# A change to a kernel

A Trainium2 kernel in Tile. Each change is traced through the code before it is run; then its result is given, and at the end why.

## The inputs

From the reference program:

~~~python
D_MODEL = 1024
BATCH = 1
SEQ = 512
DEPTH = 1
N_HEADS = 8
HEAD_DIM = 64
V_DIM = 2 * HEAD_DIM
ROPE_THETA = 10000.0
Q_BLOCK = 128
SSM_GROUP = 16
SSM_GROUPS = 32
SSM_WIDTH = SSM_GROUP * SSM_GROUPS
SSM_STATE = 64
DT_MIN = 0.001
DT_MAX = 0.1
D_FF = 2816
CONV_WIDTH = 3
EPS = 1e-6
QK_COLS = N_HEADS * 2 * HEAD_DIM
V_COLS = N_HEADS * V_DIM
GATE_COLS = 2 * D_MODEL
IN_COLS = 2 * QK_COLS + V_COLS + SSM_WIDTH + GATE_COLS
DEPTH_2 = 4
N_MIXERS = 4
N_CONV_LAYERS = (DEPTH_2 + 3) // 4
N_HGRN_LAYERS = (DEPTH_2 + 2) // 4
N_MLSTM_LAYERS = (DEPTH_2 + 1) // 4
N_SB_LAYERS = DEPTH_2 // 4
FFN_CONV = 3
CONV_WIDTH_2 = 31
HGRN_EXPAND = 128
HGRN_HEADS = D_MODEL // HGRN_EXPAND
HGRN_FDIM = HGRN_HEADS * HGRN_EXPAND
HGRN_VDIM = D_MODEL // HGRN_HEADS
HGRN_CHUNK = 32
MLSTM_INNER = 2 * D_MODEL
MLSTM_HEADS = 4
MLSTM_HDIM = MLSTM_INNER // MLSTM_HEADS
MLSTM_CONV = 4
MLSTM_QKV_BLOCK = 4
MLSTM_CHUNK = 64
SB_HEADS = 16
SB_HDIM = D_MODEL // SB_HEADS
SB_BLOCK = 128
def setup_inputs(seed=0):
    out = dict(first_inputs(seed))
    for name, value in second_inputs(seed + 1).items():
        if name != "x":
            out[name + "_2"] = value
    return out
def setup_inputs(seed=0):
    import zlib
    import numpy as np
    out = dict(_drawn_inputs(seed))
    spreads = {}
    factors = {'norm1_gain': 2.815,
     'q_norm_gain': 4.584,
     'k_norm_gain': 5.821,
     'lambda_q1': 32.119,
     'lambda_k2': 2.94,
     'subln_gain': 5.109,
     'ssm_a_re': 64.0,
     'ssm_a_im': 33.424,
     'ssm_log_dt': 200.0,
     'ssm_b_re': 47.256,
     'ssm_b_im': 47.584,
     'ssm_c_re': 47.488,
     'ssm_c_im': 47.208,
     'b_glu': 8.0,
     'norm2_gain': 3.805,
     'conv_b': 3.812,
     'ffn_conv_b_2': 6.234,
     'cc_b_pw1_2': 61.062,
     'cc_dw_b_2': 29.696,
     'cc_ln_g_2': 22.457,
     'cc_ln_b_2': 52.91,
     'cc_b_pw2_2': 12.086,
     'hg_lb_logits_2': 8.0,
     'hg_norm_g_2': 8.0,
     'ml_conv_b_2': 8.0,
     'ml_w_gates_2': 6.153,
     'ml_norm_g_2': 7.46,
     'ml_skip_2': 8.0}
    for name, (base, spread) in spreads.items():
        noise = np.random.default_rng([zlib.crc32(name.encode()), seed]).standard_normal(out[name].shape)
        drawn = base * np.exp(spread * noise) if base else spread * noise
        out[name] = jnp.asarray(drawn.astype(out[name].dtype))
    for name, factor in factors.items():
        out[name] = (out[name] * factor).astype(out[name].dtype)
    return out
~~~

## The kernel

This version passes the check below. Parts that the changes do not touch are left out, as marked.

~~~python
import math
from contextlib import ExitStack
from itertools import islice
import concourse.bass as bass
import concourse.tile as tile
import numpy as np
from concourse import mybir
F32 = mybir.dt.float32
F32R = mybir.dt.float32r
U8 = mybir.dt.uint8
AF = mybir.ActivationFunctionType
ALU = mybir.AluOpType
AX = mybir.AxisListType.X
PSUM = bass.MemoryType.PSUM
P = 128
T = 512
D = 1024
FF = 2816
# ... lines 19 to 21 left out
NEG = -1e30
NW = 4
NS = 47
NMIX = 10
HOLDS = (0, 0), (0, 0), (0, 8)
ZSILU = 4
ZEARLY = 20
POOLK = (3, 6)
SIG = 5
CONVS = ((8, 9),) * 5 + ((12, 6),) * 3
GSTEPS = (6, 2, 2, 6)
RSTEPS = (4, 6, 6)
FULL = ((0, 512),)
HALF = ((0, 256), (256, 256))
def const_arrays():
    p = np.arange(P)
    cols = {}
    cols["ident"] = np.eye(P)
    cols["s32"] = (p[:, None] % 32 == np.arange(32)[None, :])
    cols["quad"] = (p[:, None] // 4 == np.arange(32)[None, :])
    cols["mask_ts"] = np.where(p[None, :] > p[:, None], NEG, 0.0)
    cols["mask_st"] = np.where(p[:, None] > p[None, :], NEG, 0.0)
    cols["mask_sst"] = np.where(p[:, None] >= p[None, :], NEG, 0.0)
# ... lines 45 to 51 stand in the diff
        fold[4 + m, 1, :, m] = fold[12 + m, 1, :, m] = 1.0
    cols["fold"] = fold.reshape(P, 256)
    j, i, u = np.meshgrid(p // 32, np.arange(4), np.arange(4), indexing="ij")
    cols["span"] = (1.0 * ((i > j) & (u > j) & (u < i)) - 1.0 * ((i == j) & (u == j))).reshape(P, 16)
    inv = (1.0 / (10000.0 ** (np.arange(0, 64, 2, dtype=np.float32) / np.float32(64)))).astype(np.float32)
    ang = (np.arange(T, dtype=np.float32)[:, None] * inv[None, :]).astype(np.float32)
    c = np.cos(ang.astype(np.float64)).reshape(4, P, 32).transpose(1, 0, 2)
    s = np.sin(ang.astype(np.float64)).reshape(4, P, 32).transpose(1, 0, 2)
    cols["cos"] = c.reshape(P, 128)
    cols["sin"] = s.reshape(P, 128)
    off, where, parts = 0, {}, []
    for n, a in cols.items():
        a = np.asarray(a, np.float32)
        where[n] = (off, a.shape[1])
        off += a.shape[1]
        parts.append(a)
    return np.ascontiguousarray(np.concatenate(parts, 1)), where
class Ring:
    def __init__(self, tiles):
        self.t, self.i = tiles, 0
    def __call__(self):
        t = self.t[self.i % len(self.t)]
        self.i += 1
        return t
class Kern:
    def __init__(self, ctx, tc, a, consts, where):
# ... lines 78 to 84 left out
        self.banks = [psum.tile([P, T], F32, name=f"bank{i}") for i in range(8)]
        self.set_banks(mm=(0, 1, 2, 3), ax=(4, 5, 6, 7))
        keep = lambda n, dt=F32, w=T: self.const.tile([P, w], dt, name=n)
        many = lambda n, c, dt=F32, w=T: Ring([keep(f"{n}{i}", dt, w) for i in range(c)])
        self.raw = many("raw", 2, F32, 2048)
        self.wh, self.wl = many("wh", NW, F32R, 1024), many("wl", NW, F32R, 1024)
        self.rings = {"hf": many("hf", 6), "sq": many("sq", 2), "mix": many("mix", NMIX)}
        for n in ("vs", "qs", "m2", "var", "y0", "nb"):
            self.rings[n] = many(n, 1)
        self.rings["M"], self.rings["lnc"] = many("M", 2, F32, 48), many("lnc", 2, F32, 32)
        self.invx, self.matr = keep("invx", F32, P), keep("matr", F32R, 256)
        self.rings["edge"] = many("edge", 4, F32, 4)
        self.rings["st"] = many("st", 6, F32, 48)
        self.rings["vrow"] = many("vrow", 1)
        self.rings["cld"] = many("cld", 1, F32, 256)
        self.rings["R"] = many("R", 1, F32, 192)
        self.rings["vl"], self.rings["vm"] = many("vl", 2, F32, 256), many("vm", 2, F32, 296)
        mix = self.rings["mix"].t
        self.rings["ffn"], self.rings["am"], self.rings["acc"] = Ring(mix[:6]), Ring(mix[6:9]), Ring(mix[9:])
        self.temps = Ring(self.rings["mix"].t + self.rings["hf"].t)
        self.consts, self.where = consts, where
        n_p = sum(where[k][1] for k in ("ident", "s32", "quad"))
# ... lines 107 to 109 left out
        self.ident = self.c["ident"]
# ... lines 111 to 119 left out
    def set_banks(self, **names):
        self.bank = {k: Ring([self.banks[i] for i in v]) for k, v in names.items()}
    def cload(self, *names):
        o = self.where[names[0]][0]
        n = sum(self.where[k][1] for k in names)
        t = self.rings["cld"]()[:, 0:n]
        self.nc.sync.dma_start(out=t, in_=self.consts[:, o:o + n])
        return t
    def masks(self):
        if self.maskr is not None:
            return
        self.maskr = self.const.tile([P, 3, P], F32R, name="maskr")
        for i, m in enumerate(("mask_ts", "mask_st", "mask_sst")):
            self.nc.gpsimd.tensor_copy(out=self.maskr[:, i, :], in_=self.cload(m))
        self.identr = self.const.tile([P, P], F32R, name="identr")
        self.nc.gpsimd.tensor_copy(out=self.identr, in_=self.ident)
    def slot(self, name, dt=F32):
        return self.sp.tile([P, T], dt, tag="s", bufs=NS, name=name)
    def tmp(self, name="mix"):
        return self.rings[name]()
# ... lines 140 to 147 left out
    def col(self, shape, name, dt=F32):
        self.uid += 1
        n = int(np.prod(shape[1:]))
# ... lines 151 to 158 left out
    def psm(self):
        return self.bank["mm"]()
    def psa(self):
        return self.bank["ax"]()
    def vecs(self, aps, ring="vm"):
        nc = self.nc
        total = sum(ap.shape[0] for ap in aps)
        V = self.tmp(ring)[:, 0:total]
# ... lines 167 to 176 left out
        for b in range(0, total, T):
            n = min(T, total - b)
            rows = self.tmp("vrow").rearrange("p (a f) -> p a f", f=P)
            if n % P:
                nc.gpsimd.memset(rows[:, n // P, :], 0.0)
            for o, m, ap in todo:
                if b <= o < b + T:
                    o2 = o - b
                    nc.sync.dma_start(out=rows[o2 % P:o2 % P + m, o2 // P, :], in_=ap)
            ps = self.psa()
            for t in range((n + P - 1) // P):
                nc.tensor.transpose(out=ps[:, t * P:(t + 1) * P], in_=rows[:, t, :], identity=self.ident)
            nc.scalar.copy(out=V[:, b:b + n], in_=ps[:, :n])
        return outs
    def wload(self, w, k0, kt, c0, ncol, tok, eng):
# ... lines 192 to 194 left out
        nc.sync.dma_start(out=rv, in_=w[k0 * P:(k0 + kt) * P, c0:c0 + ncol].rearrange("(k p) n -> p k n", p=P))
        res = []
        n = ncol if tok else P if kt > 4 else 2 * P
        for i in range(kt // 4 if tok else ncol // n):
            src = rv[:, 4 * i:4 * i + 4, :] if tok else rv[:, :, i * n:(i + 1) * n]
            h, l = (t[:, :src.shape[1] * n].rearrange("p (k n) -> p k n", n=n) for t in (self.wh(), self.wl()))
            nc.scalar.copy(out=h, in_=src)
            eng.tensor_tensor(out=l, in0=src, in1=h, op=ALU.subtract)
            res += [(h, l)] if tok else [(h[:, :, c:c + P], l[:, :, c:c + P]) for c in range(0, n, P)]
        return res
    def split(self, src, hi, lo, eng="act"):
        nc = self.nc
        if eng == "act":
            nc.scalar.copy(out=hi, in_=src)
        else:
            nc.vector.tensor_copy(out=hi, in_=src)
        nc.vector.tensor_tensor(out=lo, in0=src, in1=hi, op=ALU.subtract)
    def mm3(self, out, wh, wl, xh, xl, start, stop):
        mm = self.nc.tensor.matmul
        i = mm(out=out, lhsT=wh, rhs=xh, start=start, stop=False)
        if self.mark is not None:
            self.after(i, self.mark)
        mm(out=out, lhsT=wl, rhs=xh, start=False, stop=False)
        return mm(out=out, lhsT=wh, rhs=xl, start=False, stop=stop)
    def wblock(self, w, kts, c0, ncol=256, tok=False, eng=None):
        res, k0 = [], 0
        for kt in kts:
            res.append((k0, kt, self.wload(w, k0, kt, c0, ncol, tok, eng or self.nc.vector)))
            k0 += kt
        return res
    def feat(self, blk, j, xh, xl, parts=FULL):
        n = sum(b[1] for b in blk)
        res = []
        for o, w in parts:
            ps = self.psm()[:, 0:w]
            c = slice(o, o + w)
            for k0, kt, tiles in blk:
                wh, wl = tiles[j]
                for k in range(kt):
                    self.mm3(ps, wh[:, k, :], wl[:, k, :], xh[k0 + k][:, c], xl[k0 + k][:, c],
# ... lines 235 to 237 left out
    def tok(self, blk, xh, xl):
        _, kt, tiles = blk[0]
        mm = self.nc.tensor.matmul
        for half in range(2):
            ps = self.psm().rearrange("p (t n) -> p t n", n=256)
            for t in range(2):
                tt = slice((2 * half + t) * P, (2 * half + t + 1) * P)
# ... lines 245 to 251 left out
        ps = self.psm()
        for k0, kt, tiles in blk:
# ... lines 254 to 260 left out
    def tok_steps(self, blk, xh, xl, use):
        _, kt, tiles = blk[0]
        mm = self.nc.tensor.matmul
        for half in range(2):
            ps = self.psm().rearrange("p (t n) -> p t n", n=256)
            for t in range(2):
                tt = slice((2 * half + t) * P, (2 * half + t + 1) * P)
# ... lines 268 to 276 left out
    def act(self, dst, parts, func=AF.Copy, **kw):
        for ps, o, w in parts:
# ... lines 279 to 286 left out
        mm = nc.tensor.matmul
# ... lines 288 to 331 left out
    def ln_scale(self, o, w, X, pool=POOLK):
# ... lines 333 to 335 left out
        m2, var = (self.tmp(n)[:, o:o + w] for n in ("m2", "var"))
        nc.scalar.activation(out=m2, in_=pm, func=AF.Square)
        def sub(k):
# ... lines 339 to 405 left out
    def load_back(self, tiles=range(8)):
# ... lines 407 to 409 left out
    def load_x(self, src, between=None):
# ... lines 411 to 413 left out
        for o, w in HALF:
# ... lines 415 to 424 left out
            for k in range(8):
                ps = self.psa()
                for t in range(2):
                    nc.tensor.transpose(out=ps[:, t * P:(t + 1) * P], in_=xt[t][k // 4][:, k % 4 * P:(k % 4 + 1) * P],
                                        identity=self.ident)
# ... lines 430 to 433 left out
    def store_x(self, dst):
        nc = self.nc
        for t in range(4):
            for h in range(2):
                ps = self.psa()
                for k in range(4):
                    nc.tensor.transpose(out=ps[:, k * P:(k + 1) * P], in_=self.X[h * 4 + k][:, t * P:(t + 1) * P],
                                        identity=self.ident)
# ... lines 442 to 447 left out
    def finish(self, dst, g, b):
        nc = self.nc
        mix = self.rings["mix"].t
        G, B = mix[6:8], mix[8:10]
        for rows, v in ((G, g), (B, b)):
# ... lines 453 to 456 left out
        xs, sums = {}, self.col([P, 4, 2, 2], "sums")
        def out(t, h):
            ps = self.psa()
            for k in range(4):
                nc.tensor.transpose(out=ps[:, k * P:(k + 1) * P], in_=self.X[h * 4 + k][:, t * P:(t + 1) * P],
                                    identity=self.ident)
# ... lines 463 to 469 left out
            m, m2, var, y, z = st[:, 0:2], st[:, 2:3], st[:, 3:4], st[:, 4:5], st[:, 5:6]
# ... lines 471 to 482 left out
    def silu_c(self, c_row):
        v, = self.vecs([c_row])
        self.cs = self.col([P, 8], "cs")
        nc, cs = self.nc, self.cs
# ... lines 487 to 490 left out
        self.exps.append(nc.scalar.activation(out=cs, in_=cs, func=AF.Exp))
        nc.vector.tensor_tensor(out=cs, in0=cs, in1=v, op=ALU.mult)
    def adaln(self, w, brow):
        nc = self.nc
        R = self.tmp("R")
        for blk in range(12):
# ... lines 497 to 503 left out
            tr = self.tmp("am")
# ... lines 505 to 508 left out
        ps = self.psa()
        Rv = R.rearrange("p (j r) -> p r j", r=4)
        for r in range(4):
            nc.tensor.matmul(out=ps[32 * r:32 * r + 32, :48], lhsT=self.c["s32"], rhs=Rv[:, r, :], start=True,
                             stop=True)
# ... lines 514 to 532 left out
        for ps, o, w in parts:
# ... lines 534 to 557 left out
    def conv_taps(self, part, w, b, j, width, dst, edge=None):
        nc = self.nc
        ps, o, n = part
        n1 = width - 1
        col = lambda s: w[:, n1 - s, j:j + 1]
        self.act(dst, [part], AF.Identity, scale=col(0), bias=b[:, j:j + 1])
# ... lines 564 to 572 left out
    def ffn(self, w_up, cw, cb, w_down, gate, stats=True, steps=None, emit=None, out=None):
        nc = self.nc
        hid = {}
        def up(jb):
            bg = self.wblock(w_up, [8], jb * 256)
            bv = self.wblock(w_up, [8], FF + jb * 256)
            halves = jb == 0
            dst = [self.tmp("ffn") for _ in range(4)]
# ... lines 581 to 598 left out
        def dn(k0, k1, last):
            xh, xl = ([hid[k][i] for k in range(k0, k1)] for i in range(2))
            wd = w_down[k0 * P:k1 * P, :]
            for nb in range(4):
                blk = self.wblock(wd, [k1 - k0], nb * 256)
                if last and nb == 2 and (stats or out is not None):
                    b2 = self.wblock(wd, [k1 - k0], 768)
                    if out is not None:
                        def use(i, part):
                            self.add_res(4 + i, [part], gate)
                            if i == 3:
                                for t in range(part[1] // P, (part[1] + part[2]) // P):
# ... lines 611 to 615 left out
                for jj in range(2):
                    n = nb * 2 + jj
                    self.add_res(n, self.feat(blk, jj, xh, xl), gate)
                    if last:
                        if emit is not None:
                            emit(n)
                        if out is not None and n == 3:
# ... lines 623 to 636 left out
        if steps is not None:
# ... lines 638 to 640 left out
    def proj_res(self, w, xh, xl, gate, mean=True, early=False):
        self.stats_begin(mean=mean)
        for n0 in (0, 4):
            b0, b1 = (self.wblock(w, [8], (n0 + i) * P) for i in (0, 2))
            tiles = [(b, jj) for b in (b0, b1) for jj in range(2)]
            if n0:
                self.down4(tiles, xh, xl, gate)
                break
            ts = [self.stat_tile(self.X[i]) for i in range(4)]
            def use(i, part):
                self.add_res(i, [part], gate)
                self.stat(*ts[i], part[1:])
            self.feats(tiles, xh, xl, use, early)
def weave(*gens):
    n = max(c for _, c in gens)
    done = [0] * len(gens)
    for i in range(n):
        for x, (g, c) in enumerate(gens):
# ... lines 659 to 661 left out
    for g, _ in gens:
        for _ in g:
            pass
def rope_tables(K, gain, name, scale):
# ... lines 666 to 668 left out
    AB = K.slot("AB" + name).rearrange("p (a t i) -> p a t i", a=2, i=64)
    A, B = AB[:, 0], AB[:, 1]
    cs = K.cload("cos", "sin").rearrange("p (a t i) -> p a t i", a=2, i=32)
    cos, sin = cs[:, 0], cs[:, 1]
    nc.gpsimd.tensor_scalar(out=g, in0=g, scalar1=scale, scalar2=None, op0=ALU.mult)
    lo, hi = slice(0, 32), slice(32, 64)
    bc = lambda x: x.unsqueeze(1).to_broadcast([P, 4, 32])
    nc.gpsimd.tensor_tensor(out=A[:, :, lo], in0=cos, in1=bc(g[:, lo]), op=ALU.mult)
    nc.gpsimd.tensor_tensor(out=A[:, :, hi], in0=cos, in1=bc(g[:, hi]), op=ALU.mult)
    nc.gpsimd.tensor_tensor(out=B[:, :, hi], in0=sin, in1=bc(g[:, lo]), op=ALU.mult)
    nc.gpsimd.tensor_scalar(out=g[:, hi], in0=g[:, hi], scalar1=-1.0, scalar2=None, op0=ALU.mult)
    nc.gpsimd.tensor_tensor(out=B[:, :, lo], in0=sin, in1=bc(g[:, hi]), op=ALU.mult)
    return A, B
def qk_heads(K, blk, tabs, name, out):
    nc = K.nc
    A, B = tabs
    rot = []
    for half, ps in enumerate(K.tok(blk, K.Hh, K.Hl)):
        q, m1, m2 = K.tmp("pair"), K.tmp("rot"), K.tmp("pair")
        flat = ps.rearrange("p t n -> p (t n)")
        nc.scalar.activation(out=m2, in_=flat, func=AF.Square)
        nc.scalar.copy(out=q, in_=flat)
        st = K.tmp("st")
        ms, y, z = st[:, 0:8], st[:, 8:16], st[:, 16:24]
        nc.vector.tensor_reduce(out=ms, in_=m2.rearrange("p (a i) -> p a i", i=64), axis=AX, op=ALU.add)
# ... lines 694 to 696 left out
        nc.vector.tensor_tensor(out=q3, in0=q3, in1=rs.unsqueeze(2).to_broadcast([P, 8, 64]), op=ALU.mult)
        q4, m14, m24 = (x.rearrange("p (t c i) -> p t c i", t=2, i=64) for x in (q, m1, m2))
        tt = slice(2 * half, 2 * half + 2)
        lo, hi = slice(0, 32), slice(32, 64)
        for dst, src, tab in ((m24[:, :, :, lo], q4[:, :, :, hi], B[:, tt, lo]),
                              (m24[:, :, :, hi], q4[:, :, :, lo], B[:, tt, hi])):
            nc.gpsimd.tensor_tensor(out=dst, in0=src, in1=tab.unsqueeze(2).to_broadcast([P, 2, 4, 32]), op=ALU.mult)
        nc.vector.tensor_tensor(out=m14, in0=q4, in1=A[:, tt, :].unsqueeze(2).to_broadcast([P, 2, 4, 64]),
                                op=ALU.mult)
        nc.vector.tensor_tensor(out=m1, in0=m1, in1=m2, op=ALU.add)
        rot.append(m1)
        yield
    for hh in range(2):
        pT = K.psm()
        for t in range(4):
            r = rot[t // 2][:, (t % 2) * 256 + hh * P:(t % 2) * 256 + (hh + 1) * P]
            nc.tensor.transpose(out=pT[:, t * P:(t + 1) * P], in_=r, identity=K.ident)
        x = K.slot(name + "T")
        nc.scalar.copy(out=x, in_=pT)
        out.append(x)
    yield
def lam_cols(K):
    nc, a = K.nc, K.a
    t = K.col([P, 4, 64], "lam")
    for i, n in enumerate(("lambda_q1", "lambda_k1", "lambda_q2", "lambda_k2")):
# ... lines 722 to 728 left out
    nc.vector.tensor_tensor(out=n, in0=s[:, 1:2], in1=s[:, 0:1], op=ALU.subtract)
    nc.vector.tensor_scalar(out=n, in0=n, scalar1=-0.2, scalar2=None, op0=ALU.add)
    return n
def diff_head(K, q, k, v, nlam, gcol, inv, dst):
    nc = K.nc
    mm = nc.tensor.matmul
    po = K.bank["po"]()
    for t in range(4):
        n = (t + 1) * P
        tt = slice(t * P, n)
        st = K.tmp("st")
        nm, sm = st[:, 0:2], st[:, 2:4]
        if t < 2:
            ps, pr = K.psa(), K.tmp("head")
            ps, pr = [ps[:, 0:n], ps[:, n:2 * n]], [pr[:, 0:n], pr[:, n:2 * n]]
        else:
            ps, pr = [K.psa()[:, 0:n] for _ in range(2)], [K.tmp("head")[:, 0:n] for _ in range(2)]
        for c in range(2):
            r = slice(c * 64, c * 64 + 64)
            mm(out=ps[c], lhsT=q[r, tt], rhs=k[r, :n], start=True, stop=False)
            mm(out=ps[c][:, tt], lhsT=K.identr, rhs=K.maskr[:, 0, :], start=False, stop=True)
            nc.vector.tensor_reduce(out=nm[:, c:c + 1], in_=ps[c], axis=AX, op=ALU.max, negate=True)
            nc.scalar.activation(out=pr[c], in_=ps[c], func=AF.Exp, bias=nm[:, c:c + 1],
# ... lines 752 to 754 left out
        nc.scalar.activation(out=pr[0], in_=pr[0], func=AF.Copy, scale=sm[:, 0:1])
        nc.vector.scalar_tensor_tensor(out=pr[0], in0=pr[1], scalar=sm[:, 1:2], in1=pr[0], op0=ALU.mult, op1=ALU.add)
        pT = K.psa()
        for s in range(t + 1):
            nc.tensor.transpose(out=pT[:, s * P:(s + 1) * P], in_=pr[0][:, s * P:(s + 1) * P], identity=K.ident)
        aT = K.tmp("head")
        nc.scalar.copy(out=aT[:, :n], in_=pT[:, :n])
        for s in range(t + 1):
            mm(out=po[:, tt], lhsT=v[:, s, :], rhs=aT[:, s * P:(s + 1) * P], start=s == 0, stop=s == t)
        if t < 3:
            yield
    sq = K.rings["sq"].t[1]
    nc.scalar.activation(out=sq, in_=po, func=AF.Square)
    pm = K.psa()
    mm(out=pm, lhsT=inv, rhs=sq, start=True, stop=True)
    var = K.tmp("var")
    nc.vector.tensor_scalar(out=var, in0=pm, scalar1=RMS_EPS, scalar2=None, op0=ALU.add)
    rs = K.rsqrt2(var, log=True)
    o = K.tmp("out") if dst is not None else K.rings["mix"].t[9]
    nc.vector.scalar_tensor_tensor(out=o, in0=po, scalar=gcol, in1=rs, op0=ALU.mult, op1=ALU.mult)
    if dst is not None:
        nc.sync.dma_start(out=dst, in_=o)
    yield
class SSM:
    def __init__(self, K, are, aim):
        nc, a = K.nc, K.a
        self.K = K
        small = Ring([K.tmp(n) for n in ("hf", "hf", "hf", "hf", "hf", "hf", "vs", "qs", "m2")])
        dtr = K.col([16, 2], "dtr")
        nc.sync.dma_start(out=dtr, in_=a["ssm_log_dt"][0].rearrange("(i g) -> i g", g=2))
        rows = small()[:16, 0:P]
        nc.gpsimd.tensor_copy(out=rows.rearrange("p (g s) -> p g s", g=2),
                              in_=dtr.unsqueeze(2).to_broadcast([16, 2, 64]))
        ps = K.psa()
        nc.tensor.transpose(out=ps[:, 0:16], in_=rows, identity=K.ident[:16, :16])
        dt = K.col([P, 16], "dt")
# ... lines 791 to 797 stand in the diff
        tt(ang[:, 0, :], aim, dt, ALU.mult)
        for w in range(1, 9):
            nc.gpsimd.tensor_scalar(out=ang[:, w, :], in0=ang[:, 0, :], scalar1=float(2 ** w), scalar2=None,
                                    op0=ALU.mult)
        n = small()[:, 0:144].rearrange("p (w i) -> p w i", i=16)
        big = 1.5 * 2.0 ** 23
        nc.gpsimd.tensor_scalar(out=n, in0=ang, scalar1=1.0 / (2 * math.pi), scalar2=None, op0=ALU.mult)
        nc.gpsimd.tensor_scalar(out=n, in0=n, scalar1=big, scalar2=None, op0=ALU.add)
        nc.gpsimd.tensor_scalar(out=n, in0=n, scalar1=big, scalar2=None, op0=ALU.subtract)
        c1 = 6.28125
        c2 = float(np.float32(np.round((2 * math.pi - c1) * 2 ** 20) / 2 ** 20))
        c3 = 2 * math.pi - c1 - c2
        for c in (c1, c2, c3):
# ... lines 811 to 827 stand in the diff
        nc.vector.reciprocal(out=den, in_=den)
        tt(cr, nr, are, ALU.mult)
        tt(x, ni, aim, ALU.mult)
        tt(cr, cr, x, ALU.add)
        tt(cr, cr, den, ALU.mult)
        tt(ci, ni, are, ALU.mult)
        tt(x, nr, aim, ALU.mult)
        tt(ci, ci, x, ALU.subtract)
        tt(ci, ci, den, ALU.mult)
        b = []
        for nm in ("ssm_b_re", "ssm_b_im"):
            t = small()[:, 0:256].rearrange("p (i c) -> p i c", c=16)
# ... lines 840 to 939 stand in the diff
    r1 = lambda n: a[n][0].rearrange("(r f) -> r f", f=P)
    r2 = lambda n: a[n][0].rearrange("k (r f) -> (k r) f", f=P)
    n1, are, aim = K.vecs([r1("norm1_gain"), a["ssm_a_re"][0].rearrange("(i g) s -> i (g s)", g=2),
                           a["ssm_a_im"][0].rearrange("(i g) s -> i (g s)", g=2)], ring="vl")
    w_in = a["w_in"][0]
    K.logexp(n1[:, 0:1], n1[:, 1:2])
    blk = []
    K.load_x(a["x"][0], lambda: blk.append(K.wblock(w_in, [8], 3072, eng=nc.gpsimd)))
    n2, sub, bglu, dcol, cw, cb = K.vecs([
        r1("norm2_gain"), r1("subln_gain"), r1("b_glu"), a["ssm_d"][0].rearrange("(q g) c -> q (g c)", q=4),
        r2("conv_w"), r1("conv_b")])
    for c, s in ((n1, -0.5), (n2, -0.5), (sub, -0.4)):
        nc.vector.tensor_scalar(out=c, in0=c, scalar1=s, scalar2=None, op0=ALU.mult)
    nbg = K.col([P, 4], "nbglu")
    nc.vector.tensor_scalar(out=nbg, in0=bglu, scalar1=-1.0, scalar2=None, op0=ALU.mult)
    K.rms_apply(n1, log=True)
    K.spill()
    mix = K.rings["mix"].t
    K.rings["rot"], K.rings["pair"] = Ring(mix[:2]), Ring(mix[2:5])
    K.rings["head"], K.rings["out"] = Ring(mix[5:8] + [K.slot("head")]), Ring([mix[8]] + [K.slot("out") for _ in range(2)])
    K.rings["glu"] = Ring(K.rings["hf"].t)
    u = []
    blk.append(K.wblock(w_in, [8], 3328, eng=nc.gpsimd))
# ... lines 963 to 969 left out
    def pair(p, q, k, v):
# ... lines 971 to 974 left out
        bv = K.wblock(w_in, [8], 2 * D + p * 256, tok=True)
        vt = K.slot("v0"), K.slot("v1")
        for half, ps in enumerate(K.tok(bv, K.Hh, K.Hl)):
            for jj in range(2):
                d = vt[jj].rearrange("p (t e) -> p t e", e=P)
                nc.scalar.copy(out=d[:, 2 * half:2 * half + 2, :], in_=ps[:, :, jj * P:(jj + 1) * P])
            yield
        v.extend(x.rearrange("p (t e) -> p t e", e=P) for x in vt)
    def heads(q, k, v):
        for hh in range(2):
            n = len(od)
            od.append(K.dram.tile([P, T], F32, name=f"od{n}") if n < 7 else None)
            yield from diff_head(K, q[hh], k[hh], v[hh], nlam, sub, inv, od[n])
    def gates():
        for n in range(8):
            blk = K.wblock(w_in, [8], 3584 + n % 2 * D + n // 2 * 256, eng=nc.gpsimd if n >= 5 else None)
            for jj in range(2):
                t = K.tmp("out")
                K.act(t, K.feat(blk, jj, K.Hh, K.Hl))
                gd.append(K.dram.tile([P, T], F32, name=f"gd{len(gd)}"))
                nc.sync.dma_start(out=gd[-1], in_=t)
                yield
    def recurrence():
        for q in range(4):
            yield from ssm.run(q, u, dcol)
    def logistic(x):
        e = K.tmp("glu")
        nc.scalar.activation(out=e, in_=x, func=AF.Abs)
        nc.scalar.activation(out=e, in_=e, func=AF.Exp, scale=-1.0)
        nc.scalar.activation(out=e, in_=e, func=AF.Ln, bias=1.0)
        nc.vector.scalar_tensor_tensor(out=x, in0=x, scalar=0.0, in1=e, op0=ALU.max, op1=ALU.add)
        K.exps.append(nc.scalar.activation(out=x, in_=x, func=AF.Exp, scale=-1.0))
    def sigmoids():
        for n in range(SIG):
# ... lines 1009 to 1011 left out
            nc.scalar.activation(out=e, in_=e, func=AF.Exp, scale=-1.0)
            nc.scalar.activation(out=e, in_=e, func=AF.Ln, bias=1.0)
            nc.vector.scalar_tensor_tensor(out=t, in0=t, scalar=0.0, in1=e, op0=ALU.min, op1=ALU.subtract)
            K.exps.append(nc.scalar.activation(out=t, in_=t, func=AF.Exp))
            yield
    def glu():
# ... lines 1018 to 1029 left out
        for nb in range(2):
            blk = K.wblock(a["w_glu"][0], [4], nb * 256)
            for jj in range(2):
                q = nb * 2 + jj
                s = K.tmp("glu")
                K.act(s, K.feat(blk, jj, gh, gl), AF.Identity, scale=-1.0, bias=nbg[:, q:q + 1])
# ... lines 1036 to 1045 left out
    for _ in pair(0, *st):
        pass
    K.masks()
    K.set_banks(mm=(0, 1, 2), y=(3,), po=(4,), ax=(5, 6, 7))
    K.logexp(u[3][:, 0:1], ssm.sw[:, 0, 0:1])
# ... lines 1051 to 1062 left out
    K.set_banks(mm=(0, 1, 2, 3), ax=(4, 5, 6, 7))
    K.rings["back"] = Ring(K.rings["hf"].t)
    def back(src):
        t = K.tmp("back")
        nc.sync.dma_start(out=t, in_=src)
        return t
    ts, oh, ol, ch, cl = ([] for _ in range(5))
    sg = lambda t: K.after(nc.scalar.activation(out=t, in_=t, func=AF.Sigmoid), *K.exps[-12:])
    for nb in range(4):
        blk = K.wblock(a["w_ssm_proj"][0], [4], nb * 256)
        for jj in range(2):
            ts.append(mix[len(ts)])
            t = ts[-1]
            if len(ts) > SIG:
                t = back(gd[4 * nb + 2 + jj])
                sg(t)
# ... lines 1079 to 1084 left out
    for nb in range(4):
        blk = K.wblock(a["w_attn_proj"][0], [8], nb * 256)
        for jj in range(2):
            t = back(gd[4 * nb + jj])
            sg(t)
# ... lines 1090 to 1097 left out
    K.ffn(a["w_up"][0], cw.rearrange("p (t j) -> p t j", j=44), cb, a["w_down"][0], None, stats=False, steps=steps,
          emit=emit)
def conformer(K, w1, b1, dw, dwb, lg, lb, w2, gate):
    nc = K.nc
    mm = nc.tensor.matmul
# ... lines 1103 to 1106 left out
    nc.vector.tensor_tensor(out=wl, in0=dw, in1=wh, op=ALU.subtract)
    dv, dhv, dlv = (x.rearrange("p (t j) -> p t j", j=8) for x in (dw, wh.bitcast(F32), wl))
# ... lines 1109 to 1112 left out
    def conv(j, u, parts, npe, npool):
        spe, spool = range(2, 2 * npe + 2, 2), range(31 - 2 * npool, 31, 2)
        sdve = [s for s in range(1, 31) if s not in spe and s not in spool]
        col = lambda s, v=dv: v[:, 30 - s, j:j + 1]
        dh, dl = [], []
        for i, s in enumerate(spe):
            if i % 4 == 0:
                n = min(4, npe - i)
                k0 = 32 - s - 2 * n
# ... lines 1122 to 1155 left out
    for jb in range(4):
        bg = K.wblock(w1, [8], D + jb * 256)
        ba = K.wblock(w1, [8], jb * 256)
        sg, us = [rsg() for _ in range(2)], [ru() for _ in range(2)]
# ... lines 1160 to 1168 left out
        K.feats([(b, jj) for jj in range(2) for b in (bg, ba)], K.Hh, K.Hl, use, jb in (0, 3))
# ... lines 1170 to 1185 left out
    K.proj_res(w2, yh, yl, gate, early=True)
def hgrn2(K, w_in, lbl, norm_g, w_out, gate):
# ... lines 1188 to 1220 left out
    def dense(hp, raw):
# ... lines 1222 to 1232 left out
        bv = K.wblock(w_in, [8], 2 * D + hp * 256, tok=True)
# ... lines 1234 to 1257 left out
    def core(h, q, f, g, v):
# ... lines 1259 to 1263 left out
        bc = ch(b)
# ... lines 1265 to 1284 left out
        A = Am[h % 2]
# ... lines 1286 to 1297 left out
        ps = K.psa()
# ... lines 1299 to 1302 left out
        nc.scalar.copy(out=A[0:64, :].rearrange("p (n c i) -> p n c i", c=2, i=64)[:, :, 1, :],
                       in_=ps[0:64, 0:256].rearrange("p (n i) -> p n i", i=64))
# ... lines 1305 to 1311 left out
        nc.scalar.copy(out=kT[:, 0:384], in_=pt[:, 0:384])
# ... lines 1313 to 1316 left out
        S = qq
# ... lines 1318 to 1327 left out
        sq, on = kk, kd
# ... lines 1329 to 1343 left out
    K.set_banks(mm=(0, 1, 2), ax=(3, 4, 5, 6, 7))
    cur = []
    for _ in dense(0, cur):
# ... lines 1347 to 1355 left out
    K.set_banks(mm=(0, 1, 2, 3), ax=(4, 5, 6, 7))
    K.load_back()
    K.proj_res(w_out, oh, ol, gate)
def mlstm(K, w_up, cw, cb, w4, wg, bg, ng, skip, w_down, gate):
# ... lines 1360 to 1366 left out
    def setup():
# ... lines 1368 to 1371 left out
        for x in range(3):
            t = K.temp()
            src = wg[x * 2048:(x + 1) * 2048, :].rearrange("(j g o) m -> g j (o m)", g=32, o=4)
# ... lines 1375 to 1393 left out
    def bd(dst, src):
# ... lines 1395 to 1402 left out
    K.set_banks(mm=(0, 1, 2, 3), ax=(4, 5, 6))
# ... lines 1404 to 1406 left out
    for jb in range(0, 8, 2):
        tiles = [(blk, jj) for blk in (K.wblock(w_up, [8], (jb + i) * 256) for i in range(2)) for jj in range(2)]
# ... lines 1409 to 1416 left out
        for j in range(jb * 2, jb * 2 + 4):
# ... lines 1418 to 1429 left out
            pv = K.psa()
# ... lines 1431 to 1436 left out
    K.set_banks(mm=(0, 1, 2, 3), ax=(4, 5, 6))
# ... lines 1438 to 1461 left out
    for _ in range(ZEARLY):
        next(zs)
    K.logexp((cur["z"] if ZSILU else x)[:, 0:1], x[:, 0:1])
    nc.scalar.copy(out=graw[:16, :], in_=pgate[:16, :])
# ... lines 1466 to 1504 left out
    mm = nc.tensor.matmul
# ... lines 1506 to 1511 left out
    def core(h, out):
# ... lines 1513 to 1524 left out
        S = [K.psa() for _ in range(4)]
# ... lines 1526 to 1561 left out
        mm(out=pmb, lhsT=K.ident[0:4, h:h + 1].to_broadcast([4, P]), rhs=m[0:4, :], start=True, stop=True)
        den, fl = K.tmp("var"), K.tmp("nb")
# ... lines 1564 to 1570 left out
        K.stats_begin(4, mat=inv)
# ... lines 1572 to 1621 left out
        K.set_banks(mm=(0, 1, 2, 3), ax=(4, 5, 6, 7))
# ... lines 1623 to 1629 left out
    K.set_banks(mm=(0, 1), pq=(2, 3), ax=(4, 5, 6, 7))
# ... lines 1631 to 1637 left out
        K.mark = nxt["S"]
        for _ in islice(p, a):
            pass
        K.mark = None
        for _ in c:
            pass
        K.mark = nxt["mm"]
        for _ in p:
            pass
        K.mark = None
        cur = nxt
    for _ in post(3, cur):
        pass
def stick(K, w_qkv, w_out, gate):
    nc = K.nc
    mm = nc.tensor.matmul
# ... lines 1654 to 1657 left out
    V = {}
# ... lines 1659 to 1661 left out
    def dense(i, out):
        pb, jj = i // 2, i % 2
        if jj == 0:
            V[pb] = [[rv().rearrange("p (t e) -> p t e", e=P) for _ in range(2)] for _ in range(2)]
            bv = K.wblock(w_qkv, [8], 2 * D + pb * 256, tok=True)
# ... lines 1667 to 1718 left out
        nc.scalar.copy(out=x[0:64, :], in_=po[0:64, :])
# ... lines 1720 to 1725 left out
    def split_o(t, new=lambda: K.slot("o", F32R)):
# ... lines 1727 to 1731 left out
        K.order(nc.sync.dma_start(out=t, in_=od[i]))
# ... lines 1733 to 1739 left out
        for k0, k1 in ((0, 2), (2, 6)):
# ... lines 1741 to 1745 left out
    K.set_banks(mm=(0, 1, 2), po=(3,), ax=(4, 5, 6, 7))
# ... lines 1747 to 1749 left out
    for _ in dense(0, cur):
# ... lines 1751 to 1763 left out
    K.set_banks(mm=(0, 1), po=(2, 3), ax=(4, 5, 6, 7))
# ... lines 1765 to 1771 left out
    K.set_banks(mm=(0, 1, 2, 3), ax=(4, 5, 6, 7))
# ... lines 1773 to 1775 left out
    K.stats_begin(vadd=nc.vector)
# ... lines 1777 to 1790 left out
        ps = K.psa()
# ... lines 1792 to 1799 left out
        ps = K.psm()[:, 0:n1]
        part4(n, ps, slice(o1, o1 + n1), range(8))
        done(n, (ps, o1, n1))
def second_block(K, first=0, last=3, src=None, dst=None):
    nc, a = K.nc, K.a
    def rows(name, *idx):
# ... lines 1806 to 1816 left out
    def cols(i, which):
# ... lines 1818 to 1851 left out
        for _ in steps:
# ... lines 1853 to 1857 left out
    for i in range(first, last + 1):
# ... lines 1859 to 1865 left out
        elif i == 2:
            cw, cb, ng, sk = K.vecs([rows("ml_conv_w_2", 0), rows("ml_conv_b_2"), rows("ml_norm_g_2"),
# ... lines 1868 to 1875 left out
        cw = V[i][3].rearrange("p (t j) -> p t j", j=44)
# ... lines 1877 to 1884 left out
    second_block(K, src=lambda steps, emit: first_block(K, steps, emit), dst=out[0])
# ... lines 1886 to 1904 left out
~~~

## The check

Each version is built for the chip and then run in the instruction-level simulator with its race detector on. The run must end, and the outputs must be finite and agree with the reference within bounds. A version can fail by a data race, a semaphore race, a deadlock, NaN or inf, wrong values, a read of memory that it has not written, or a refusal by the build. The simulator fills memory that was never written with NaN and refuses most reads of bytes that still belong to an earlier tile. Tile gives a tile its slot at its first write; tiles of one tag take their slots in the order in which the code first writes them, while other ready work may be reordered; a deadlock over slots is found when the kernel is built.

## Change 1, to the kernel above

~~~diff
--- before.py
+++ after.py
@@ -45,7 +45,6 @@
     cols["ntri"] = -1.0 * (p[:, None] >= p[None, :])
     cols["chunk"] = (p[:, None] <= p[None, :]) & (p[:, None] // 32 == p[None, :] // 32)
     cols["next"] = (p[:, None] // 32 + 1 == p[None, :] // 32) & (p[:, None] // 64 == p[None, :] // 64)
-    cols["half"] = ((p[:, None] // 16) % 2 == np.arange(P)[None, :] // 64)
     fold = np.zeros((P, 2, 4, 32))
     for m in range(4):
         fold[m, 0, :, m] = fold[8 + m, 0, :, m] = 1.0
@@ -791,7 +790,7 @@
         nc.scalar.activation(out=dt, in_=ps[:, 0:16], func=AF.Exp)
         tt = lambda o, x, y, op: nc.gpsimd.tensor_tensor(out=o, in0=x, in1=y, op=op)
         new = lambda n: K.col([P, 16], n)
-        mag = self.mag = new("mag")
+        mag = new("mag")
         tt(mag, are, dt, ALU.mult)
         nc.scalar.activation(out=mag, in_=mag, func=AF.Exp)
         ang = small()[:, 0:144].rearrange("p (w i) -> p w i", i=16)
@@ -811,17 +810,34 @@
             nc.vector.scalar_tensor_tensor(out=ang, in0=n, scalar=-c, in1=ang, op0=ALU.mult, op1=ALU.add)
         lim = 3.1415925
         nc.gpsimd.tensor_scalar(out=ang, in0=ang, scalar1=lim, scalar2=-lim, op0=ALU.min, op1=ALU.max)
-        tr = K.slot("trig")[:, 0:432].rearrange("p (a w i) -> p a w i", a=3, i=16)
-        self.cw, self.sw, self.nsw = tr[:, 0], tr[:, 1], tr[:, 2]
+        tr = K.slot("trig")
+        tv = tr[:, 0:288].rearrange("p (a w i) -> p a w i", a=2, i=16)
+        self.cw, self.sw = tv[:, 0], tv[:, 1]
         nc.scalar.activation(out=self.sw, in_=ang, func=AF.Sin)
         nc.scalar.activation(out=self.cw, in_=ang, func=AF.Sin, scale=0.5)
         tt(self.cw, self.cw, self.cw, ALU.mult)
         nc.gpsimd.tensor_scalar(out=self.cw, in0=self.cw, scalar1=-2.0, scalar2=1.0, op0=ALU.mult, op1=ALU.add)
-        nc.gpsimd.tensor_scalar(out=self.nsw, in0=self.sw, scalar1=-1.0, scalar2=None, op0=ALU.mult)
-        nr, ni, den, x, cr, ci = (new(m) for m in ("nr", "ni", "den", "x", "cr", "ci"))
-        tt(nr, mag, self.cw[:, 0, :], ALU.mult)
-        nc.gpsimd.tensor_scalar(out=nr, in0=nr, scalar1=-1.0, scalar2=None, op0=ALU.add)
-        tt(ni, mag, self.sw[:, 0, :], ALU.mult)
+        lam = tr[:, 288:448].rearrange("p (x k i) -> p x k i", x=2, i=16)
+        lr, li = self.lr, self.li = lam[:, 0], lam[:, 1]
+        nc.gpsimd.memset(lr[:, 0, :], 1.0)
+        nc.gpsimd.memset(li[:, 0, :], 0.0)
+        mk = mag
+        for w, k in enumerate((1, 2, 4)):
+            if w:
+                m2 = new(f"mag{k}")
+                tt(m2, mk, mk, ALU.mult)
+                mk = m2
+            tt(lr[:, k, :], mk, self.cw[:, w, :], ALU.mult)
+            tt(li[:, k, :], mk, self.sw[:, w, :], ALU.mult)
+        self.mag4 = mk
+        x = new("x")
+        for o, u0, u1, op in ((lr, lr, li, ALU.subtract), (li, li, lr, ALU.add)):
+            tt(x, u1[:, 2, :], li[:, 1, :], ALU.mult)
+            tt(o[:, 3, :], u0[:, 2, :], lr[:, 1, :], ALU.mult)
+            tt(o[:, 3, :], o[:, 3, :], x, op)
+        nr, den, cr, ci = (new(m) for m in ("nr", "den", "cr", "ci"))
+        ni = li[:, 1, :]
+        nc.gpsimd.tensor_scalar(out=nr, in0=lr[:, 1, :], scalar1=-1.0, scalar2=None, op0=ALU.add)
         tt(den, are, are, ALU.mult)
         tt(x, aim, aim, ALU.mult)
         tt(den, den, x, ALU.add)
@@ -840,100 +856,138 @@
             nc.sync.dma_start(out=t, in_=a[nm][0].rearrange("(i g) s c -> (g s) i c", g=2))
             b.append(t)
         bc = lambda v: v.unsqueeze(2).to_broadcast([P, 16, 16])
-        self.bb = []
         tmp = small()[:, 0:256].rearrange("p (i c) -> p i c", c=16)
-        for x0, x1, op in ((b[0], b[1], ALU.subtract), (b[1], b[0], ALU.add)):
-            bd = small()
-            nc.gpsimd.memset(bd, 0.0)
-            bv = bd.rearrange("p (i g c) -> p i g c", g=2, c=16)
-            r = small()[:, 0:256].rearrange("p (i c) -> p i c", c=16)
-            tt(r, x0, bc(cr), ALU.mult)
+        self.B = K.slot("ssmB").rearrange("p (x i c) -> p x i c", x=2, c=16)
+        for x, (x0, x1, op) in enumerate(((b[0], b[1], ALU.subtract), (b[1], b[0], ALU.add))):
+            tt(self.B[:, x], x0, bc(cr), ALU.mult)
             tt(tmp, x1, bc(ci), ALU.mult)
-            for g in range(2):
-                s = slice(64 * g, 64 * g + 64)
-                tt(bv[s, :, g, :], r[s], tmp[s], op)
-            ps = K.psa()
-            for q in range(4):
-                nc.tensor.transpose(out=ps[:, q * P:(q + 1) * P], in_=bd[:, q * P:(q + 1) * P], identity=K.ident)
-            self.bb.append(K.slot("bb"))
-            nc.scalar.copy(out=self.bb[-1], in_=ps)
-        self.cm = []
-        hm = K.cload("half")
-        for nm, sg in (("ssm_c_re", 1.0), ("ssm_c_im", -1.0)):
+            tt(self.B[:, x], self.B[:, x], tmp, op)
+        self.C = K.slot("ssmC").rearrange("p (x i c) -> p x i c", x=2, c=16)
+        for x, (nm, sg) in enumerate((("ssm_c_re", 1.0), ("ssm_c_im", -1.0))):
             rows = small().rearrange("p (q g s) -> p q g s", q=4, g=2)
             for g in range(2):
                 nc.sync.dma_start(out=rows[:, :, g, :], in_=a[nm][0].rearrange("(q j) c s -> (j c) q s", q=4))
-            half = hm.rearrange("p (g s) -> p g s", g=2).unsqueeze(1).to_broadcast([P, 4, 2, 64])
-            tt(rows, rows, half, ALU.mult)
             ps = K.psa()
             for q in range(4):
                 nc.tensor.transpose(out=ps[:, q * P:(q + 1) * P], in_=rows[:, q].rearrange("p g s -> p (g s)"),
                                     identity=K.ident)
-            t = K.slot("cm")
-            nc.scalar.activation(out=t, in_=ps, func=AF.Copy, scale=sg)
-            self.cm.append(t)
+            pv = ps.rearrange("p (i g c) -> p i g c", g=2, c=16)
+            for g in range(2):
+                s = slice(64 * g, 64 * g + 64)
+                nc.scalar.activation(out=self.C[s, x], in_=pv[s, :, g, :], func=AF.Copy, scale=sg)
         C = self.c32 = K.slot("c32").rearrange("p (i w) -> p i w", w=32)
         S = self.s32 = K.slot("s32").rearrange("p (i w) -> p i w", w=32)
-        f = small.t + [K.tmp("vrow"), K.rings["sq"].t[0]] + [K.slot("sw") for _ in range(2)]
-        self.tab = [[*f[2 * i:2 * i + 2], f[4][:, 256 * i:256 * i + 256]] for i in range(2)]
-        self.work = [f[5:9], f[9:13]]
         nc.gpsimd.memset(C[:, :, 0:1], 1.0)
         nc.gpsimd.memset(S[:, :, 0:1], 0.0)
         tmp = small()[:, 0:256].rearrange("p (i w) -> p i w", w=16)
         for lev in range(5):
-            w = 2 ** lev
-            cw, sw = (v[:, lev, :].unsqueeze(2).to_broadcast([P, 16, w]) for v in (self.cw, self.sw))
-            A, B = C[:, :, 0:w], S[:, :, 0:w]
-            for dst, u0, u1, op in ((C, A, B, ALU.subtract), (S, B, A, ALU.add)):
-                o = dst[:, :, w:2 * w]
-                tt(tmp[:, :, 0:w], u1, sw, ALU.mult)
-                tt(o, u0, cw, ALU.mult)
-                tt(o, o, tmp[:, :, 0:w], op)
-    def tables(self, i):
-        K = self.K
-        g = K.nc.gpsimd
-        C, S, tmp = self.tab[i % 2]
-        g.tensor_copy(out=C[:, 0:32], in_=self.c32[:, i, :])
-        g.tensor_copy(out=S[:, 0:32], in_=self.s32[:, i, :])
-        for lev in range(5, 9):
-            w = 2 ** lev
-            c, s, ns = (v[:, lev, i:i + 1] for v in (self.cw, self.sw, self.nsw))
-            for dst, u0, u1, k in ((C, C, S, ns), (S, S, C, s)):
-                o = dst[:, w:2 * w]
-                K.nc.scalar.activation(out=tmp[:, 0:w], in_=u1[:, 0:w], func=AF.Copy, scale=k)
-                K.nc.scalar.activation(out=o, in_=u0[:, 0:w], func=AF.Copy, scale=c)
-                g.tensor_tensor(out=o, in0=o, in1=tmp[:, 0:w], op=ALU.add)
-        return C, S
+            self.double(C, S, slice(0, 16), lev, tmp)
+        f = small.t + [K.tmp("vrow"), K.rings["sq"].t[0]]
+        self.work, self.cs, self.rho, self.tmp = f[0:4], f[4:6], f[6], f[7]
+        self.taps, self.bb = f[8], f[9:11]
+        self.bd, self.cd = ([K.slot(n) for _ in range(2)] for n in ("bd", "cd"))
+        self.c0 = K.slot("c0")
+        for t in (*self.bd, *self.cd, self.c0, self.taps, self.rho):
+            nc.gpsimd.memset(t, 0.0)
+    def double(self, C, S, tiles, lev, tmp):
+        tt = lambda o, x, y, op: self.K.nc.gpsimd.tensor_tensor(out=o, in0=x, in1=y, op=op)
+        w, n = 2 ** lev, tiles.stop - tiles.start
+        cw, sw = (v[:, lev + 2, tiles].unsqueeze(2).to_broadcast([P, n, w]) for v in (self.cw, self.sw))
+        A, B = C[:, :, 0:w], S[:, :, 0:w]
+        for dst, u0, u1, op in ((C, A, B, ALU.subtract), (S, B, A, ALU.add)):
+            o = dst[:, :, w:2 * w]
+            tt(tmp[:, :, 0:w], u1, sw, ALU.mult)
+            tt(o, u0, cw, ALU.mult)
+            tt(o, o, tmp[:, :, 0:w], op)
+    def tables(self, q):
+        tiles = slice(4 * q, 4 * q + 4)
+        C, S = (x.rearrange("p (j n) -> p j n", n=P) for x in self.cs)
+        for o, x in ((C, self.c32), (S, self.s32)):
+            self.K.nc.scalar.copy(out=o[:, :, 0:32], in_=x[:, tiles, :])
+        tmp = self.tmp[:, 0:256].rearrange("p (j n) -> p j n", n=64)
+        for lev in (5, 6):
+            self.double(C, S, tiles, lev, tmp)
+    def powers(self, src, q, k0, conj, dst):
+        tt = lambda o, x, y, op: self.K.nc.gpsimd.tensor_tensor(out=o, in0=x, in1=y, op=op)
+        t0, t1 = (self.tmp[:, o:o + 256].rearrange("p (k j c) -> p k j c", k=4, c=16) for o in (0, 256))
+        re, im = (src[:, x, 4 * q:4 * q + 4].unsqueeze(1).to_broadcast([P, 4, 4, 16]) for x in range(2))
+        lr, li = (v[:, k0:k0 + 4, 4 * q:4 * q + 4].unsqueeze(3).to_broadcast([P, 4, 4, 16])
+                  for v in (self.lr, self.li))
+        sub, add = (ALU.add, ALU.subtract) if conj else (ALU.subtract, ALU.add)
+        for d, x0, x1, op in ((dst[0], re, im, sub), (dst[1], im, re, add)):
+            dv = d.rearrange("p (k j g c) -> p k j g c", k=4, g=2, c=16)
+            tt(t0, x0, lr, ALU.mult)
+            tt(t1, x1, li, ALU.mult)
+            for g in range(2):
+                s = slice(64 * g, 64 * g + 64)
+                tt(dv[s, :, :, g, :], t0[s], t1[s], op)
+    def prepare(self, q):
+        K, nc = self.K, self.K.nc
+        self.tables(q)
+        self.powers(self.B, q, 0, False, self.bd)
+        for x in range(2):
+            ps = K.psa()
+            for k in range(4):
+                nc.tensor.transpose(out=ps[:, k * P:(k + 1) * P], in_=self.bd[x][:, k * P:(k + 1) * P], identity=K.ident)
+            nc.scalar.copy(out=self.bb[x], in_=ps)
+        self.powers(self.C, q, 1, True, self.cd)
+        c0 = self.c0[:, 0:256].rearrange("p (x j g c) -> p x j g c", x=2, g=2, c=16)
+        for g in range(2):
+            s = slice(64 * g, 64 * g + 64)
+            nc.gpsimd.tensor_copy(out=c0[s, :, :, g, :], in_=self.C[s, :, 4 * q:4 * q + 4])
+        nc.scalar.copy(out=self.rho.rearrange("p (j n) -> p j n", n=P)[:, :, 1:P],
+                       in_=self.mag4[:, 4 * q:4 * q + 4].unsqueeze(2).to_broadcast([P, 4, P - 1]))
     def run(self, q, u, dcol):
         K, nc = self.K, self.K.nc
-        v, g = nc.vector, nc.gpsimd
+        v = nc.vector
         mm = nc.tensor.matmul
+        self.prepare(q)
+        yield
+        ub = u[q].rearrange("p (n k) -> p k n", k=4)
+        part = [slice(32 * j, 32 * j + 32) for j in range(4)]
+        t, (C, S) = self.work, self.cs
+        for j, r in enumerate(part):
+            c = slice(j * P, (j + 1) * P)
+            pb = K.psm()
+            for x in range(2):
+                o = pb[:, x * P:(x + 1) * P]
+                for k in range(4):
+                    mm(out=o, lhsT=self.bb[x][r, k * P:(k + 1) * P], rhs=ub[r, 3 - k, :], start=k == 0, stop=k == 3)
+                nc.scalar.copy(out=t[2 * x][:, c], in_=o)
+        for o, x0, x1, op, y in ((t[1], t[0], C, None, None), (t[3], t[2], S, ALU.add, t[1]),
+                                 (t[2], t[2], C, None, None), (t[0], t[0], S, ALU.subtract, t[2])):
+            v.tensor_tensor(out=o, in0=x0, in1=x1, op=ALU.mult)
+            if op is not None:
+                v.tensor_tensor(out=o, in0=y, in1=o, op=op)
+        yield
+        for o, x in ((t[1], t[3]), (t[3], t[0])):
+            v.tensor_tensor_scan(out=o, data0=self.rho, data1=x, initial=0.0, op0=ALU.mult, op1=ALU.add)
+        for o, x0, x1 in ((t[0], C, t[1]), (t[1], S, t[1]), (t[2], C, t[3]), (t[3], S, t[3])):
+            v.tensor_tensor(out=o, in0=x0, in1=x1, op=ALU.mult)
+        v.tensor_tensor(out=t[0], in0=t[0], in1=t[3], op=ALU.subtract)
+        v.tensor_tensor(out=t[2], in0=t[2], in1=t[1], op=ALU.add)
+        ps = K.psa()
+        c0 = self.c0[:, 0:256].rearrange("p (x c) -> p x c", x=2)
+        for j, r in enumerate(part):
+            cd = [x.rearrange("p (k c) -> p k c", c=P)[:, 0:3, r] for x in self.cd]
+            for o, w in ((ps[r, 0:32], [c0[:, x, r] for x in range(2)]),
+                         (ps[r, 32:P].rearrange("p (k c) -> p k c", c=32), cd)):
+                for x in range(2):
+                    mm(out=o, lhsT=self.bd[x][:, r], rhs=w[x], start=x == 0, stop=x == 1, tile_position=(0, 32 * j))
+            nc.scalar.copy(out=self.taps.rearrange("p (k c) -> p k c", c=P)[r, :, r],
+                           in_=ps[r, 0:P].rearrange("p (k c) -> p k c", c=32))
+        yield
         y = K.bank["y"]()
-        for j in range(4):
-            i = 4 * q + j
-            C, S = self.tables(i)
-            r = slice(32 * j, 32 * j + 32)
-            br, bi = K.psm(), K.psm()
-            for x, pb in enumerate((br, bi)):
-                mm(out=pb, lhsT=self.bb[x][r, q * P:(q + 1) * P], rhs=u[q][r, :], start=True, stop=True)
-            t = self.work[i % 2]
-            for o, x0, x1 in ((t[0], br, C), (t[1], bi, S), (t[2], bi, C), (t[3], br, S)):
-                v.tensor_tensor(out=o, in0=x0, in1=x1, op=ALU.mult)
-            g.tensor_tensor(out=t[0], in0=t[0], in1=t[1], op=ALU.add)
-            g.tensor_tensor(out=t[2], in0=t[2], in1=t[3], op=ALU.subtract)
-            rho = self.mag[:, i:i + 1].to_broadcast([P, T])
-            for o, x in ((t[1], t[0]), (t[3], t[2])):
-                v.tensor_tensor_scan(out=o, data0=rho, data1=x, initial=0.0, op0=ALU.mult, op1=ALU.add)
-            for e, o, x0, x1 in ((v, t[0], C, t[1]), (v, t[1], S, t[1]), (v, t[2], C, t[3]), (g, t[3], S, t[3])):
-                e.tensor_tensor(out=o, in0=x0, in1=x1, op=ALU.mult)
-            g.tensor_tensor(out=t[0], in0=t[0], in1=t[3], op=ALU.subtract)
-            g.tensor_tensor(out=t[2], in0=t[2], in1=t[1], op=ALU.add)
-            for x, s in ((0, t[0]), (1, t[2])):
-                mm(out=y[r, :], lhsT=self.cm[x][:, q * P + 32 * j:q * P + 32 * j + 32], rhs=s, start=x == 0, stop=x == 1,
-                   tile_position=(0, 32 * j))
-            if j < 3:
-                yield
-        v.scalar_tensor_tensor(out=u[q], in0=u[q], scalar=dcol[:, q:q + 1], in1=y, op0=ALU.mult, op1=ALU.add)
+        yv = y.rearrange("p (k n) -> p k n", n=P)
+        for k in range(4):
+            mm(out=yv[:, k:4, :], lhsT=self.taps[:, k * P:(k + 1) * P], rhs=ub[:, 0:4 - k, :], start=k == 0, stop=False)
+        for j, r in enumerate(part):
+            for k in range(4):
+                for x, s in ((0, t[0]), (1, t[2])):
+                    mm(out=yv[r, k, 1:P], lhsT=self.cd[x][:, k * P + 32 * j:k * P + 32 * j + 32],
+                       rhs=s[:, j * P:(j + 1) * P - 1], start=False, stop=x == 1 and k == 3,
+                       tile_position=(0, 32 * j))
+        v.scalar_tensor_tensor(out=ub, in0=ub, scalar=dcol[:, q:q + 1], in1=yv, op0=ALU.mult, op1=ALU.add)
         yield
 def first_block(K, steps=None, emit=None):
     nc, a = K.nc, K.a
~~~

### Trace

1. Diff, in order.
   - `const_arrays`: column block "half" goes.
   - `SSM.__init__`: `self.mag` becomes local. "trig" is a whole slot holding cw, sw and a five-power table `lam`. `nsw` goes, and `mag2`, `mag4` come from `K.col`.
   - B and C move to slots "ssmB" and "ssmC", replacing bb, cm and the masked rows.
   - Working tiles are re-dealt from `small.t`, vrow and sq[0]. New slots bd (2), cd (2), c0.
   - New methods `double`, `tables`, `powers`, `prepare`.
   - `run` handles one q with blocks of 4 samples: PSUM via psm (pb), psa (ps) and bank y.

2. Trig and power views. 2*9*16 = 288 and 288:448 is 160 = 2*5*16, inside 512. Powers 0 (memsets), 1, 2, 4 come from the loop with w = 0, 1, 2, whose `ang[:, w, :]` is 2^w times the angle. Power 3: `x = u1[2]*li[1]`, `o[3] = u0[2]*lr[1]`; for lr this is lr2*lr1 - li2*li1, for li it is li2*lr1 + lr2*li1. Both are right, and slots 1 and 2 exist before. `self.mag4 = mk` is mag^4. `nr = lr[1]-1` and `ni = li[1]` match the removed values. `cr, ci` code then reads the same names.

3. Does the scratch ring alias live data? Calls of `small()`: rows 0, ang 1, n 2, b 3 and 4, tmp 5, C rows 6 and 7, last tmp 8. Nine tiles, no wrap. Then f has 11: work f0-3, cs f4-5, rho f6, tmp f7, taps f8, bb f9-10. Memsets of f6 and f8 follow the transposes and doubling that used them, on the same tile objects, so Tile orders them. No tile is handed to two names.

4. Rotations. `double` uses index `lev + 2`, so level 0 turns by 4 theta; lev 6 reads index 8, the last of 9. In the constructor w = 1..16 fills 32 columns of c32. In `tables` w = 32 and 64 fill 32:128 after the copy of 0:32, with tmp [P,4,64] = 256. All 512 columns of both cs tiles are written before `run` reads them, so no unwritten NaN reaches the products.

5. `powers`, q=0: t0, t1 are 256-column halves of tmp shaped (4,4,16); k0=0 reads powers 0..3, k0=1 reads 1..4, inside five. q=3 takes i = 12:16. GpSimd operands have three free dims, all in SBUF. Each g writes only its 64 partitions and its 16 columns; the other half keeps the constructor's memset zeros, since nothing else writes bd or cd. With C stored as (re, -im), conj gives re*lr + im*li and im*lr - re*li, which is (Re, -Im) of C lambda^k.

6. C layout: transposed columns are (q j8 c), viewed as (i g c) with i = 16; ACT copies partitions 64g:64g+64 of `pv[s, :, g, :]` into `C[s, x]`. This replaces the half mask exactly. c0 copies [64,2,4,16] to [64,2,4,16]. B is two tensors of 256, filling its slot.

7. Input stage. bb is the transpose of bd block k: partitions (j g c). For j=0, `bb[x][0:32, kP:(k+1)P]` with `ub[0:32, 3-k, :]` gives [128,128], four accumulating matmuls, start at k=0. x=1 then starts in the same bank, clearing bits for the finished x=0 group; the Trainium skill (PSUM) says a `first_mm` clears bits, not data, so the x=0 sums stand. j = 0..3 rotate through the three mm banks. Can two row tiles meet in one bank? The fourth pb returns to the first bank only behind ACT copies of its former contents, which depend on those matmuls. Closed.

8. Scan. t1 = re*C, t3 = t1 + im*S; t2 = im*C, t0 = t2 - re*S. Scans: t1 from t3, then t3 from t0; old t3 is consumed first. rho column 0 of each j block stays zero from the memset, others mag4, so one 512-long scan restarts at 128, 256, 384. Back rotation gives t0 = C t1 - S t3, t2 = C t3 + S t1. Correct, all on the vector engine.

9. Taps. `ps[r, 0:32]` then `ps[r, 32:P]`: sequential groups in one quadrant, each complete before the next start. Output rows are input channels, columns output channels; cd blocks 0..2 are powers 1..3, c0 power 0. ACT writes only `taps[r, k, r]`; the off-diagonal is memset. Full 128 contraction rows, so only column tiles, with tile position matching output partition.

10. Bank y. k=0 tap starts over all 4*128 columns and 128 partitions; k=1..3 accumulate in blocks k:4 using `ub` blocks 0:4-k. State matmuls add to `yv[r, k, 1:P]` with state n-1, N=127; cd block k is lambda^(k+1), and column 0 rightly gets none. Does the incomplete stop marking matter? The stop flag is set only on matmuls at k=3. `last_mm` has no observable effect on hardware per the skill (PSUM), and `diff_head` already reads all of `ps[c]` after a stop on columns tt only. The final update writes `ub` in place through matching [P,4,128] views.

11. Persistence across yields. Taps zeros, rho, bb, cs and work must now survive other generators between yields, where previously tables and work were consumed within one step. Printed users of hf include the "glu" users `logistic`, `sigmoids`, `glu`, and `back`. The interleave is in lines 1051 to 1062, left out. `diff_head` uses var, st, head and sq[1], not sq[0]. No printed line overwrites these tiles during recurrence, but this one is not fully closable.

12. Slots. Old SSM: trig, bb 2, cm 2, c32, s32, sw 2 = 9. New: trig, B, C, c32, s32, bd 2, cd 2, c0 = 10. One more held against NS=47. Estimated neighbours: H 16, head 1, out 2, AB 2, u 4, two pairs 12, giving 47 with the ten. It just fits if the hidden lines hold no further slot; H and u counts are not printed. Later glu slots can take those SSM releases.

13. Removed names: "half", `mag`, `nsw`, `cm`, `tab`. The printed outside use is `ssm.sw[:, 0, 0:1]`, still present. cload of "cos", "sin" remains contiguous.

14. Forecast: the algebra, PSUM flags and operand shapes all close. The riskiest new access is the read of persistent taps and rho in hf-family tiles across yields, closed as far as printed by the one-time memset and the disjoint block writes; the tight slot count is the second risk. A pass is expected.

Verdict before the run: it passes the check (chance of passing: 77 in 100).

### Result

The version passed the check. It also gave the right result on a Trainium2 chip.

## Why change 1 passed

A near version failed with a data race:

~~~text
PsumBankConflict: PSUM bank conflict (core 0): PE WRITE(bank1_67) and the earlier PE WRITE(bank1_67) both use PSUM bank 1, partitions 0-31, and nothing orders them: the earlier instruction is PE instruction #682 and engine PE is only synchronized with PE instructions through #638. PSUM collision: two Tensor Engine matmuls from different row tiles (stationary operands at SBUF partitions 0 and 32, tiling mode 32x128) write the same PSUM bank quadrant (partitions 0-127 and 0-127) without ordering. The PE array runs different row tiles of one tiling mode concurrently; on trn2 this is NRT error 1004 (PSUM_COLLISION) at 4 or more fp32 columns per matmul and silently wrong sums at 1-2 columns.
[cut]
~~~

From that version to this one (the hunks that bear on the fault; 2 others are left out):

~~~diff
--- before.py
+++ after.py
@@ -946,18 +946,20 @@
         ub = u[q].rearrange("p (n k) -> p k n", k=4)
         part = [slice(32 * j, 32 * j + 32) for j in range(4)]
-        bank = [K.psm(), K.psm()]
-        for x, pb in enumerate(bank):
-            for j, r in enumerate(part):
+        t, (C, S) = self.work, self.cs
+        for j, r in enumerate(part):
+            c = slice(j * P, (j + 1) * P)
+            pb = K.psm()
+            for x in range(2):
+                o = pb[:, x * P:(x + 1) * P]
                 for k in range(4):
-                    mm(out=pb[:, j * P:(j + 1) * P], lhsT=self.bb[x][r, k * P:(k + 1) * P], rhs=ub[r, 3 - k, :],
-                       start=k == 0, stop=k == 3)
-        t, (C, S) = self.work, self.cs
-        br, bi = bank
-        for o, x0, x1 in ((t[0], br, C), (t[1], bi, S), (t[2], bi, C), (t[3], br, S)):
+                    mm(out=o, lhsT=self.bb[x][r, k * P:(k + 1) * P], rhs=ub[r, 3 - k, :], start=k == 0, stop=k == 3)
+                nc.scalar.copy(out=t[2 * x][:, c], in_=o)
+        for o, x0, x1, op, y in ((t[1], t[0], C, None, None), (t[3], t[2], S, ALU.add, t[1]),
+                                 (t[2], t[2], C, None, None), (t[0], t[0], S, ALU.subtract, t[2])):
             v.tensor_tensor(out=o, in0=x0, in1=x1, op=ALU.mult)
-        v.tensor_tensor(out=t[0], in0=t[0], in1=t[1], op=ALU.add)
-        v.tensor_tensor(out=t[2], in0=t[2], in1=t[3], op=ALU.subtract)
+            if op is not None:
+                v.tensor_tensor(out=o, in0=y, in1=o, op=op)
         yield
-        for o, x in ((t[1], t[0]), (t[3], t[2])):
+        for o, x in ((t[1], t[3]), (t[3], t[0])):
             v.tensor_tensor_scan(out=o, data0=self.rho, data1=x, initial=0.0, op0=ALU.mult, op1=ALU.add)
         for o, x0, x1 in ((t[0], C, t[1]), (t[1], S, t[1]), (t[2], C, t[3]), (t[3], S, t[3])):
~~~

The easiest place to break is the input stage of `run`. Its matmuls contract over 32 rows, `lhsT=self.bb[x][r, k * P:(k + 1) * P]`, so each j is a different row tile of the PE array.

The near version took `bank = [K.psm(), K.psm()]` and wrote all four j into `pb[:, j * P:(j + 1) * P]` of one bank. The message names just that: row tiles at SBUF partitions 0 and 32, both writing bank 1, nothing ordering them. Those partitions are j=0 and j=1. Disjoint columns do not help. The message and the Trainium skill (PSUM) state the same rule: different row tiles may not write one bank at once, and software must order them.

The passing code calls `pb = K.psm()` inside the j loop. With `mm=(0, 1, 2)`, neighbouring row tiles get different banks. The fourth call can return to the first bank, but `nc.scalar.copy(out=t[2 * x][:, c], in_=o)` has read it by then. Tile makes the later matmul wait for that ACT read, which itself waited for the earlier matmuls. Within one j, x=0 and x=1 share a row tile, and a PE write there does not clear finished x=0 data.

The later matmuls of `run` contract over all 128 partitions and differ only in column tile.

The trace in hindsight. Step 7 decided it: it asked whether two row tiles meet in one bank and closed it with the three-bank ring and the ACT copies. Step 14 is false in "persistent taps and rho in hf-family tiles": `small` lists six "hf" tiles first, so `f[0:6]` are work and cs; `rho` is `f[6]`, the "vs" tile, and `taps` is `f[8]`, the "m2" tile. Steps 11 and 12 rested on left-out lines, the interleave of the generators and the slot total of 47; the pass settles that the build fits and that no overwrite there spoiled this run. Step 1 is wrong on one small point: `tables` is not a new method, since the diff removes `def tables(self, i):` and writes it anew as `def tables(self, q):`.

To carry over: when a change issues matmuls whose operands start at different 32-partition offsets of SBUF, check that no two such row tiles of one tiling mode write the same PSUM bank quadrant unless something orders them, as here a read on another engine, which the later matmul must wait for; disjoint columns do not separate them.
